# A change to a kernel

A Trainium2 kernel in raw Bass. Each change is traced through the code before it is run; then its result is given, and at the end why.

## The inputs

From the reference program:

~~~python
D_MODEL = 1024
BATCH = 1
SEQ = 2048
DEPTH = 2
DEC_BATCH = 8
DEC_SEQ = 16
PAST_LEN = 128
CHUNK = 64
N_PAST_CHUNKS = 8
PAST_BAND = N_PAST_CHUNKS * CHUNK
BAND = (N_PAST_CHUNKS + 1) * CHUNK
MIX_WIDTH = 3 * D_MODEL // 4
X_WIDTH = D_MODEL // 4
D_INNER = MIX_WIDTH + X_WIDTH
HD_A = 64
H_A = MIX_WIDTH // HD_A
REL_CLIP = 128
DK_B = 128
DV_B = 128
H_B = MIX_WIDTH // DK_B
H_X = 4
HD_X = X_WIDTH // H_X
N_MEM = 256
N_MIXERS = 2
N_A = (DEPTH + 1) // 2
N_B = DEPTH // 2
D_PROJ = 3 * MIX_WIDTH + X_WIDTH + D_INNER
EPS = 1e-6
NEG = -1e30
F32 = jnp.float32
kernel_name = 'hybrid_streaming_encoder_step'
_drawn_inputs = setup_inputs
def setup_inputs(seed: int = 0) -> dict:
    key = jax.random.key(seed)
    ks = jax.random.split(key, 18)
    band_len = min(PAST_BAND, PAST_LEN)
    def nrm(k, shape, s=1.0):
        return s * jax.random.normal(k, shape, F32)
    return {
        'x_prompt': nrm(ks[0], (BATCH, SEQ, D_MODEL)),
        'x_sample': nrm(ks[1], (DEC_BATCH, DEC_SEQ, D_MODEL)),
        'cache_a_k': nrm(ks[2], (N_A, DEC_BATCH, band_len, H_A, HD_A)),
        'cache_a_v': nrm(ks[3], (N_A, DEC_BATCH, band_len, H_A, HD_A)),
        'state_b': nrm(ks[4], (N_B, DEC_BATCH, H_B, DK_B, DV_B), 0.3),
        'cache_mem_k': nrm(ks[5], (DEPTH, DEC_BATCH, N_MEM, H_X, HD_X)),
        'cache_mem_v': nrm(ks[6], (DEPTH, DEC_BATCH, N_MEM, H_X, HD_X)),
        'mem_prompt': nrm(ks[7], (BATCH, N_MEM, D_MODEL)),
        'ln_g': 1.0 + nrm(ks[8], (DEPTH, D_MODEL), 0.02),
        'w_in': nrm(ks[9], (DEPTH, D_MODEL, D_PROJ), D_MODEL ** -0.5),
        'w_out': nrm(ks[10], (DEPTH, D_INNER, D_MODEL), D_INNER ** -0.5),
        'rel_bias_table': nrm(ks[11], (N_A, H_A, 2 * REL_CLIP + 1), 0.5),
        'lower_bounds': nrm(ks[12], (N_B, MIX_WIDTH)),
        'hgrn_norm_g': 1.0 + nrm(ks[13], (N_B, MIX_WIDTH), 0.02),
        'mem_norm_g': 1.0 + nrm(ks[14], (DEPTH, D_MODEL), 0.02),
        'w_mem_kv': nrm(ks[15], (DEPTH, D_MODEL, 2 * X_WIDTH), D_MODEL ** -0.5),
        'final_g': 1.0 + nrm(ks[16], (D_MODEL,), 0.02),
    }
def setup_inputs(seed=0):
    import zlib
    import numpy as np
    out = dict(_drawn_inputs(seed))
    spreads = {}
    factors = {'hgrn_norm_g': 6.024, 'mem_norm_g': 2.773, 'final_g': 2.858}
    for name, (base, spread) in spreads.items():
        noise = np.random.default_rng([zlib.crc32(name.encode()), seed]).standard_normal(out[name].shape)
        drawn = base * np.exp(spread * noise) if base else spread * noise
        out[name] = __import__('jax').numpy.asarray(drawn.astype(out[name].dtype))
    for name, factor in factors.items():
        out[name] = (out[name] * factor).astype(out[name].dtype)
    return out
~~~

## The kernel

This version passes the check below. Parts that the changes do not touch are left out, as marked.

~~~python
from contextlib import ExitStack
import concourse.bass as bass
from concourse import mybir
F32 = mybir.dt.float32
F32R = mybir.dt.float32r
U32 = mybir.dt.uint32
ALU = mybir.AluOpType
ACT = mybir.ActivationFunctionType
AX_X = mybir.AxisListType.X
P = 128
D = 1024
KD = D // P
# ... lines 13 to 32 left out
PASSES, TERMS, WPAIRS = NT // 4, 7, NG // 2
STEPS = TERMS * WPAIRS
ORDER = [0, 1, 2] + list(range(GG // 2, NG // 2)) + list(range(3, GG // 2))
def place(step):
    p, r = divmod(step, STEPS)
# ... lines 38 to 44 left out
def wait(eng, sem, value):
    if not (isinstance(value, int) and value <= 0):
        eng.wait_ge(sem, value)
def counted(eng, value):
    return value if isinstance(value, int) else eng.to_reg(value)
def sweep(eng, first, last, per, body):
# ... lines 51 to 53 left out
    if n > 1:
        with eng.Fori(1, n) as i:
# ... lines 56 to 82 left out
class Ahead:
# ... lines 84 to 88 left out
    def wait(self, eng):
        eng.wait_ge(self.sem, 16 * len(self.loads))
class Keep:
# ... lines 92 to 102 left out
    def widen(self, eng, ext, ext_row, h):
        eng.wait_ge(self.s_row, 16)
        eng.dma_start(ext[h:h + 1], ext_row[h:h + 1].unsqueeze(1).to_broadcast([1, P, 768])).then_inc(self.s_ext, 16)
class Early:
# ... lines 107 to 132 left out
    def left(self, eng, s_stx):
        eng.wait_ge(self.s_ko, 16 * 5)
        eng.wait_ge(self.s_last, 16)
        for i in range(2):
            eng.wait_ge(s_stx[i], 16 * (NT // 2))
# ... lines 138 to 189 left out
class Sample:
    STEPS = 4
    def __init__(self, sem, sb, far):
        self.ins = sb("sm_in", [P, 4, MIX])
# ... lines 194 to 239 left out
class Halves:
    SLOTS = TERMS + 2
    SUMS = {0: ((0, 0), (1, 1), ALU.add), 2: ((1, 0), (0, 0), ALU.subtract), 4: ((0, 1), (1, 1), ALU.subtract),
            5: ((0, 0), (0, 1), ALU.add), 6: ((1, 0), (1, 1), ALU.add)}
    PLAIN = {1: (0, 0), 3: (1, 1)}
    def __init__(self, nc, sem, l):
        self.nc, self.l = nc, l
        self.sum, self.hi, self.lo = {}, {}, {}
        self.s_raw, self.s_hi, self.s_lo, self.s_add = (sem(f"x{l}_{n}") for n in ("raw", "hi", "lo", "add"))
# ... lines 249 to 266 left out
    def source(self, p, j):
        if p == 0:
            return self.raw0[self.PLAIN[j]][:] if j in self.PLAIN else self.of(self.sum, p, j)
        return self.of(self.sum, p, j) if j == 0 else {1: self.raw[0, 0], 2: self.raw[1, 0], 3: self.raw[1, 1],
                                                       4: self.raw[0, 1], 5: self.raw[0, 0], 6: self.spare}[j]
    MADE = {0: {0: 1, 2: 2, 4: 3, 5: 4, 6: 5}, 1: {0: 1, 6: 2, 2: 3, 5: 4, 4: 5}}
    def add(self, nc, dve, p, j):
        a, b, op = self.SUMS[j]
        raw = self.raw if p else self.raw0
        if p:
            dve.wait_ge(self.s_add, 5 * p + self.MADE[1][j] - 1)
            if j == 5:
                dve.wait_ge(self.s_lo, TERMS * p + 2)
        nc.vector.tensor_tensor(self.source(p, j), raw[a][:], raw[b][:], op).then_inc(self.s_add, 1)
    def high(self, nc, act, p, j):
        if j in self.SUMS:
            act.wait_ge(self.s_add, 5 * p + self.MADE[min(p, 1)][j])
        nc.scalar.copy(self.of(self.hi, p, j), self.source(p, j)).then_inc(self.s_hi, 1)
    def low(self, nc, dve, p, j):
        dve.wait_ge(self.s_hi, TERMS * p + j + 1)
        nc.vector.tensor_tensor(self.of(self.lo, p, j), self.source(p, j), self.of(self.hi, p, j).bitcast(F32),
                                ALU.subtract).then_inc(self.s_lo, 1)
class Terms:
    SUMS = {0: ((0, 0), (1, 1), ALU.add), 1: ((1, 0), (1, 1), ALU.add), 3: ((0, 0), (0, 1), ALU.add),
            5: ((1, 0), (0, 0), ALU.subtract), 6: ((0, 1), (1, 1), ALU.subtract)}
    PLAIN = {2: (1, 1), 4: (0, 0)}
# ... lines 293 to 298 stand in the diff
        self.s_w = [sem.software(f"pj{l}_w{i}") for i in range(2)]
        self.s_dve, self.s_pool, self.s_hi, self.s_lo, self.s_mm = (sem(f"pj{l}_{n}") for n in ("wdve", "wpool", "wh", "wl", "mm"))
        self.s_tst = {j: sem(f"pj{l}_tst{j}") for j in range(TERMS)}
        self.s_tld = [sem(f"pj{l}_tld{j}") for j in range(TERMS)]
    def raws(self, buf, ahead):
        self.raw.append(buf)
        self.first.append(ahead)
        ahead.loads = [(buf[:], self.pairs[ORDER[len(self.raw) - 1]])]
    def term(self, j, sb, shadowed):
        l = self.l
        self.hi[j] = sb(f"pj{l}_wh{j}", [P, 4, P], F32R)
        with ExitStack() as shadow:
            self.sum[j] = shadowed(shadow)(f"pj{l}_wt{j}", [P, 4, P])
        self.lo[j] = sb(f"pj{l}_wl{j}", [P, 4, P], F32R)
    def raw_of(self, c, at):
        r, k = at
        return self.raw[c % 2][:, 4 * k:4 * k + 4, r * P:(r + 1) * P]
    def source(self, step):
        p, c, j = place(step)
        return self.raw_of(c, self.PLAIN[j]) if p == 0 and j in self.PLAIN else self.sum[j][:]
    def loaded(self, eng, c):
        if c < 2:
            self.first[c].wait(eng)
        else:
            eng.wait_ge(self.s_w[c % 2], 16 * (c // 2))
    def summed(self, eng, c, j):
        if j in self.ON_DVE:
            eng.wait_ge(self.s_dve, len(self.ON_DVE) * c + self.ON_DVE.index(j) + 1)
        else:
            eng.wait_ge(self.s_pool, len(self.ON_POOL) * c + self.ON_POOL.index(j) + 1)
    def add(self, nc, eng, step):
        _, c, j = place(step)
# ... lines 331 to 342 stand in the diff
    def fetch(self, sp, step):
        p, c, j = place(step)
        sp.wait_ge(self.s_mm, step - TERMS + 1)
        if p == 1:
            sp.wait_ge(self.s_tst[j], 16 * (c + 1))
        sp.dma_start(self.sum[j][:], self.tsum[c, j]).then_inc(self.s_tld[j], 16)
    def high(self, nc, act, step):
        p, c, j = place(step)
        if p > 0:
            act.wait_ge(self.s_tld[j], 16 * ((p - 1) * WPAIRS + c + 1))
        elif j in self.PLAIN:
            self.loaded(act, c)
            wait(act, self.s_mm, step - TERMS + 1)
        else:
            self.summed(act, c, j)
# ... lines 358 to 364 stand in the diff
                                       in1=self.hi[j][:].bitcast(F32), op0=ALU.mult, op1=ALU.subtract).then_inc(self.s_lo, 1)
class Room:
    WIDE = 2 * (HALF + SHALF)
    def outs(self, l, sb):
        self.out = [sb(f"pj{l}_out{i}", [P, 2, self.WIDE]) for i in range(2)]
        self.sig = sb(f"pj{l}_sig", [P, 2, self.WIDE])
    def sums(self, l, sb):
        self.ss, self.ms, self.rs = (sb(f"pj{l}_{n}", [P, 4 * (PASSES - 1)]) for n in ("ss", "ms", "rs"))
class Chain:
    def __init__(self, eng, sem):
        self.eng, self.sem, self.n = eng, sem, 0
    def __call__(self, ins):
        self.n += 1
        ins.then_inc(self.sem, 1)
        self.eng.wait_ge(self.sem, self.n)
def hybrid_encoder(nc, x_prompt, x_sample, cache_a_k, cache_a_v, state_b, cache_mem_k, cache_mem_v, mem_prompt,
                   ln_g, w_in, w_out, rel_bias_table, lower_bounds, hgrn_norm_g, mem_norm_g, w_mem_kv, final_g,
                   y_prompt, y_sample, a_k_prompt, a_v_prompt, b_state_prompt, mem_k_prompt, mem_v_prompt,
                   a_k_sample, a_v_sample, b_state_sample):
    top = ExitStack()
    with top, nc.allow_non_contiguous_dma(reason="channel vectors onto partitions, and the small bias table"):
        def dram(name, shape):
# ... lines 387 to 481 left out
def begin(nc, sem, sb_in, ps_in, v, x, w, x_of, keep):
# ... lines 483 to 509 left out
    with ExitStack() as ctx:
# ... lines 511 to 518 left out
        TP = [[ps(f"bg_tp{i}{h}", [P, 512]) for h in range(2)] for i in range(2)]
        KV = [ps(f"bg_kv{i}", [P, 512]) for i in range(4)]
        with nc.Block() as block:
# ... lines 522 to 570 left out
            def _(act):
# ... lines 572 to 592 left out
                for s in range(S_ALL):
# ... lines 594 to 598 left out
                    if s == LAST:
                        act.wait_ge(x.s_raw, x.evacuated)
                        for j in range(4):
                            x.high(nc, act, 0, j)
                            w.high(nc, act, j)
                            if j == 0:
                                values(0)
                        x.high(nc, act, 0, 4)
                        x.high(nc, act, 0, 5)
# ... lines 608 to 626 left out
            def _(dve):
# ... lines 628 to 651 left out
                for s in range(S_ALL):
# ... lines 653 to 656 left out
                    if is_mem(s):
                        t = mem_rows(s)
                        for h in range(2):
                            dve.wait_ge(s_tp, 2 * s + h + 1)
                            for l in range(DEPTH):
                                nc.vector.tensor_tensor(xT[l][:, 4 * h:4 * h + 4, t * P:(t + 1) * P],
                                                        TP[s % 2][h][:].rearrange("p (k n) -> p k n", n=P),
                                                        g_mem[:, l, 4 * h:4 * h + 4].unsqueeze(2).to_broadcast([P, 4, P]),
                                                        ALU.mult).then_inc(s_xT, 1)
                    else:
                        for h in range(2):
                            dve.wait_ge(s_tp, 2 * s + h + 1)
                            turned = TP[s % 2][h][:].rearrange("p (k n) -> p k n", n=P)
# ... lines 670 to 689 left out
                for j in range(6):
                    x.low(nc, dve, 0, j)
                for j in range(4):
                    w.low(nc, dve, j)
# ... lines 694 to 698 left out
            def _(pe):
                def tile(s):
# ... lines 701 to 706 left out
                    for k in range(KD):
                        ins = nc.tensor.transpose(TP[s % 2][k // 4][:, (k % 4) * P:(k % 4 + 1) * P],
# ... lines 709 to 742 left out
def project(nc, l, sem, ps_in, v, x, w, x_of, proj, keep, room, early, samp, opening):
    ident, g_ln, neg_half = v["ident"], v["g_ln"], v["neg_half"]
    ALL, TILES = PASSES * STEPS, 4 * (PASSES - 1)
    s_cp, s_cb, s_sig, s_post = (sem(f"pj{l}_{n}") for n in ("cp", "cb", "sig", "post"))
    s_mm = w.s_mm
# ... lines 748 to 767 left out
        return step // TERMS
    def before(q):
        p, c = divmod(q, WPAIRS)
        return sum(2 * COUNT[kind_of(i)] * (p + (i < c)) for i in range(WPAIRS))
    def each(q):
        return COUNT[kind_of(q % WPAIRS)]
    def gates_stored(q):
        return 16 * sum(1 + 2 * (i < WPAIRS) for i in range(q) if kind_of(i % WPAIRS) == forget)
    def stored(q):
        return 16 * sum(1 + 2 * (i < WPAIRS) for i in range(q % 2, q + 1, 2))
    with ExitStack() as ctx:
        ps = ps_in(ctx)
        if room is None:
            room, sb = Room(), v["sb_in"](ctx)
            with ExitStack() as shadow:
                room.last = v["sb_in"](shadow)(f"pj{l}_sig_last", [P, 2, room.WIDE])
            room.nat = [sb(f"pj{l}_nat{i}", [P, D]) for i in range(2)]
            room.outs(l, sb)
            room.junk = sb(f"pj{l}_junk", [P, D], mybir.dt.bfloat16)
            room.sums(l, sb)
        WIDE, nat, out, sig, junk, ss, ms, rs = (
            room.WIDE, room.nat, room.out, room.sig, room.junk, room.ss, room.ms, room.rs)
        sigs = [sig] * (PASSES - 1) + [sig if l else room.last]
# ... lines 791 to 797 stand in the diff
            n = x.width(p)
            at = SHALF if p else 0
            return bass.AP(out[q % 2][:].tensor, row * WIDE + (HALF + SHALF if h else at),
                           [[2 * WIDE, P], [WIDE * (step != "across") + (HALF + SHALF - at) * (step != "down"), 2], [1, n]])
        def half(q, row, h):
            return halves(q, row, h, "down")[:, 0]
        def twice(a, n):
            return a.unsqueeze(1).to_broadcast([P, 2, n])
        def row_of(q, row):
            p = q // WPAIRS
            return slice(0, WIDE) if p == 0 else slice(SHALF, SHALF + 2 * HALF)
        if not l:
            opening.stores = [stored(PASSES * WPAIRS - 2 + i) for i in range(2)]
        with nc.Block() as block:
            @block.sync
            def _(sp):
                def store(q):
                    p, c = divmod(q, WPAIRS)
                    if kind_of(c) == plain:
                        sp.wait_ge(s_cb, 4 * q + 4)
                    else:
                        sp.wait_ge(s_post, before(q) + 2 * each(q))
# ... lines 820 to 830 left out
                def load_sample(c, j):
                    tok = slice(SEQ, NTOK)
                    if (c, j) == (1, 2):
# ... lines 834 to 836 left out
                        sp.wait_ge(x.s_lo, TERMS * PASSES)
                        sp.wait_ge(s_tp, TURNED + 2 * TILES)
                        sp.wait_ge(s_mm, STEPS * (PASSES - 1))
# ... lines 840 to 850 left out
                def load_band(c, j):
                    if (c, j) == (2, 2):
                        for i in range(2):
                            sp.wait_ge(s_st[i], stored(WPAIRS - 2 + i))
                        sp.wait_ge(x.s_lo, TERMS * PASSES)
                        sp.wait_ge(s_mm, STEPS * (PASSES - 1))
# ... lines 857 to 867 left out
                else:
                    w.keep(sp, 2)
                    w.keep(sp, 4)
                w.keep(sp, 5)
                w.keep(sp, 6)
                for t in range(ALL + 2 * TERMS):
                    step = t - 1 + TERMS
                    if t >= 1 and STEPS <= step < ALL:
                        w.fetch(sp, step)
                    step = t - 3 + TERMS
                    if t >= 3 and step < STEPS:
                        w.keep(sp, step)
                    if t >= 9 and (t - 9) % TERMS == 0 and pair(t - 9) < PASSES * WPAIRS and not each(pair(t - 9)):
                        store(pair(t - 9))
                    if t >= 11 and (t - 11) % TERMS == 0 and pair(t - 11) < PASSES * WPAIRS and each(pair(t - 11)):
                        store(pair(t - 11))
                    if l and place(t)[0] == PASSES - 1:
                        load_sample(*place(t)[1:])
                    if not l and place(t)[0] == PASSES - 1:
                        load_band(*place(t)[1:])
            @block.gpsimd
            def _(pool):
# ... lines 890 to 896 stand in the diff
                def load_tile(i):
                    if i == 0 and l:
                        pool.wait_ge(s_tp, TURNED)
                    wait(pool, s_tp, TURNED + 2 * (i - 1) if i > 1 else 0)
                    pool.dma_start(nat[i % 2][:], x_of(4 + i)).then_inc(s_in[i % 2], 16)
                if l:
                    early.left(pool, v["s_stx"])
                for j in w.ON_POOL:
                    w.add(nc, pool, j)
                for t in range(ALL):
                    step = t - 1 + TERMS
                    if t >= 1 and step < STEPS and step % TERMS in w.ON_POOL:
                        w.add(nc, pool, step)
                    p, c, j = place(t)
                    if l == 0 and (p, c, j) == (PASSES - 1, 4, 0):
                        pool.wait_ge(s_rs, TILES)
                        pool.wait_ge(s_xn, TILES)
                        pool.wait_ge(s_post, before((PASSES - 1) * WPAIRS))
                        opening.blank(nc)
                    if p == 0 and j == 2 and c + 2 < WPAIRS:
                        load_raw(c + 2)
                    if p < PASSES - 1:
# ... lines 919 to 925 left out
            def _(act):
                def copy(step):
                    q, j = divmod(step, TERMS)
                    n = x.width(q // WPAIRS)
                    act.wait_ge(s_mm, step + 1)
                    if j == 0:
                        if q >= 2:
                            act.wait_ge(s_st[q % 2], stored(q - 2))
                        nc.scalar.copy(halves(q, 0, 0, "both"), twice(BANK[0][:, 0:n], n)).then_inc(s_cp, 1)
                    else:
                        row, h = (1, 0) if j == 1 else (0, 1)
                        nc.scalar.copy(half(q, row, h), BANK[j][:, 0:n]).then_inc(s_cp, 1)
# ... lines 938 to 953 left out
                def evacuate(i, kh):
                    p, r = divmod(i, 4)
                    act.wait_ge(s_tp, TURNED + 2 * i + kh + 1)
                    act.wait_ge(x.s_lo, TERMS * (p + 1))
                    for k in range(4):
                        ins = nc.scalar.mul(x.raw[kh, r // 2][:, k, (r % 2) * P:(r % 2 + 1) * P], TP[:, k * P:(k + 1) * P],
                                            g_ln[:, l, 4 * kh + k:4 * kh + k + 1])
                        ins.then_inc(x.s_raw, 1) if k == 3 else None
                def first_half(n):
                    i, kh = TURNS[n]
                    act.wait_ge(s_tp, n + 1)
                    for k in range(4):
                        ins = nc.scalar.mul(x.raw0[kh, (i - 1) // 2][:, k, place_of(i)], SPACE[n % 8][:, k * P:(k + 1) * P],
                                            g_ln[:, l, 4 * kh + k:4 * kh + k + 1])
                    ins.then_inc(s_rawa, 1)
                if l == 0:
                    w.high(nc, act, 4)
                    act.wait_ge(x.s_raw, x.evacuated)
                    x.high(nc, act, 0, 6)
                    w.high(nc, act, 5)
                    w.high(nc, act, 6)
                else:
                    early.left(act, v["s_stx"])
                    for n in range(len(TURNS)):
# ... lines 978 to 993 stand in the diff
                        w.high(nc, act, step)
                    for row, lag in ((1, 8), (0, 9)):
                        q, r = divmod(t - lag, TERMS)
                        if r == 0 and 0 <= q < PASSES * WPAIRS and each(q):
                            sigmoid(q, row)
                    p, c, j = place(t)
                    if p < PASSES - 1:
                        if c in (1, 3, 5, 7) and j == 1:
                            square(4 * p + c // 2)
                        if c in (2, 4, 6, 8) and j == 3:
                            evacuate(4 * p + c // 2 - 1, 0)
                        if c in (3, 5, 7, 9) and j == 0:
                            evacuate(4 * p + c // 2 - 1, 1)
                        if (c, j) in ((9, 6), (10, 2)):
                            x.high(nc, act, p + 1, c - 9)
                        for at, term in ((2, 2), (3, 3), (4, 4), (5, 5), (6, 6)):
                            if (c, j) == (WPAIRS - 1, at):
                                act.wait_ge(s_mm, STEPS * (p + 1) - TERMS + term - 1)
                                x.high(nc, act, p + 1, term)
                    if l and p == PASSES - 1 and j == 5 and 6 <= c < 6 + samp.STEPS:
                        samp.carry(nc, act, c - 5)
            @block.vector
            def _(dve):
                def combine(step):
                    q, j = divmod(step, TERMS)
                    n = x.width(q // WPAIRS)
                    dve.wait_ge(s_mm, step + 1)
                    if j == 2:
                        dve.wait_ge(s_cp, 3 * q + 2)
                        to, what, op = halves(q, 0, 0, "down"), twice(BANK[2][:, 0:n], n), ALU.add
                    if j == 3:
                        dve.wait_ge(s_cp, 3 * q + 3)
                        dve.wait_ge(s_cb, 4 * q + 1)
                        to, what, op = halves(q, 0, 0, "both"), B52[:, :, 0:n], ALU.subtract
                    if j == 4:
                        dve.wait_ge(s_cb, 4 * q + 2)
                        to, what, op = halves(q, 0, 1, "down"), twice(BANK[4][:, 0:n], n), ALU.add
                    if j == 6:
                        dve.wait_ge(s_cb, 4 * q + 3)
                        to, what, op = halves(q, 0, 0, "both"), B76[:, :, 0:n], ALU.add
# ... lines 1034 to 1046 left out
                def first_half(n):
                    i, kh = TURNS[n]
                    dve.wait_ge(s_tp, n + 1)
                    turned = SPACE[n % 8].rearrange("p (k n) -> p k n", n=P)
                    gain = g_ln[:, l, 4 * kh:4 * kh + 4].unsqueeze(2)
                    if i == 0:
                        for h, at in enumerate((0, HALF)):
                            nc.vector.tensor_tensor(x.raw0[kh, h][:, :, at:at + SHALF], turned[:, :, h * SHALF:(h + 1) * SHALF],
                                                    gain.to_broadcast([P, 4, SHALF]), ALU.mult).then_inc(x.s_raw, 1)
                    else:
                        nc.vector.tensor_tensor(x.raw0[kh, (i - 1) // 2][:, :, place_of(i)], turned, gain.to_broadcast([P, 4, P]), ALU.mult
                                                ).then_inc(x.s_raw, 1)
                if l == 0:
                    w.low(nc, dve, 4)
                    x.add(nc, dve, 0, 6)
                    x.low(nc, dve, 0, 6)
                    w.low(nc, dve, 5)
                    w.low(nc, dve, 6)
                else:
                    early.left(dve, v["s_stx"])
                    for n in (0, 1, 3, 4):
                        first_half(n)
                    dve.wait_ge(x.s_raw, 6)
                    dve.wait_ge(s_rawa, 2)
                    x.add(nc, dve, 0, 0)
                    w.add(nc, dve, 0)
# ... lines 1073 to 1107 stand in the diff
                        w.low(nc, dve, step)
                    for row, lag in ((1, 9), (0, 10)):
                        q, r = divmod(t - lag, TERMS)
                        if r == 0 and 0 <= q < PASSES * WPAIRS and each(q):
                            gated(q, row)
                    p, c, j = place(t)
                    if p < PASSES - 1:
                        i = 4 * p + c // 2
                        if c in (1, 3, 5, 7) and j == 3:
                            dve.wait_ge(s_sq, i + 1)
                            nc.vector.tensor_scalar(ms[:, i:i + 1], ss[:, i:i + 1], 1.0 / D, EPS, ALU.mult, ALU.add).then_inc(s_ms, 1)
                        if c in (1, 3, 5, 7) and j == 6:
                            dve.wait_ge(s_rs, i + 1)
                            nc.vector.tensor_scalar(nat[i % 2][:], nat[i % 2][:], rs[:, i:i + 1], None, ALU.mult).then_inc(s_xn, 1)
                        for at, term in (((9, 4), 0), ((10, 0), 6), ((10, 5), 2), ((11, 5), 5), ((12, 1), 4)):
                            if (c, j) == at:
                                dve.wait_ge(x.s_raw, RAWS + 8 * (p + 1))
                                if l == 0 and p == 0 and term == 0:
                                    dve.wait_ge(keep.s_out, 128)
                                    dve.wait_ge(keep.s_row, 16)
                                x.add(nc, dve, p + 1, term)
                        for at, term in (((10, 2), 0), ((11, 1), 1)):
                            if (c, j) == at:
                                x.low(nc, dve, p + 1, term)
                        for at, term in ((3, 2), (4, 3), (5, 4), (6, 5)):
                            if (c, j) == (WPAIRS - 1, at):
                                x.low(nc, dve, p + 1, term)
                    if 0 < p < PASSES and (c, j) == (0, 0):
                        x.low(nc, dve, p, 6)
                    if l and p == PASSES - 1 and (c, j) == (5, 5):
                        samp.product(nc, dve)
                    if l and p == PASSES - 1 and j == 5 and 6 <= c < 6 + samp.STEPS:
                        samp.step(nc, dve, c - 5)
            @block.tensor
            def _(pe):
                def turn(i, kh):
                    pe.wait_ge(s_xn, i + 1)
                    if i or kh:
                        pe.wait_ge(x.s_raw, RAWS + 2 * i + kh)
                    elif l:
                        pe.wait_ge(x.s_raw, RAWS)
                        pe.wait_ge(s_rawa, len(ON_ACT))
                    for k in range(4):
                        at = (4 * kh + k) * P
                        ins = nc.tensor.transpose(TP[:, k * P:(k + 1) * P], nat[i % 2][:, at:at + P], ident[:])
                    ins.then_inc(s_tp, 1)
                def first_turn(n):
                    i, kh = TURNS[n]
                    pe.wait_ge(early.s_xn, i + 1)
                    if n == 8:
                        pe.wait_ge(x.s_raw, 2)
                    if n == 9:
                        pe.wait_ge(x.s_raw, 3)
                    for k in range(4):
                        at = (4 * kh + k) * P
                        ins = nc.tensor.transpose(SPACE[n % 8][:, k * P:(k + 1) * P], early.x[i][:, at:at + P], ident[:])
                    ins.then_inc(s_tp, 1)
                if l:
                    for n in range(len(TURNS)):
                        first_turn(n)
# ... lines 1168 to 1181 stand in the diff
                    ins.then_inc(s_mm, 1)
                    if p < PASSES - 1 and c in (2, 4, 6, 8) and j in (1, 5):
                        turn(4 * p + c // 2 - 1, j // 4)
class Next:
    MASKED, BLK = 6, P // 4
    def __init__(self, sem, sb):
        self.q, self.f, self.k = (sb(f"hg_{n}", [P, MIX]) for n in ("q", "f", "k"))
        self.vT = sb("hg_vT", [P, MG, P])
        self.gate = sb("hg_gate", [P, KD, P])
        self.xq = sb("hg_xq", [P, 2, P])
        self.masks = sb("hg_masks", [P, self.MASKED, P])
        self.own = sb("hg_own", [P, self.MASKED, self.BLK])
        self.s_ldt, self.s_ldv, self.s_ldq, self.s_ldg = (sem(f"hg_{n}") for n in ("ldt", "ldv", "ldq", "ldg"))
    @staticmethod
    def cols(proj, g, n, t):
        return proj[g:g + n, :, t * P:(t + 1) * P].rearrange("g p n -> p g n")
    def load_values(self, sp, proj, t):
        sp.dma_start(self.vT[:], self.cols(proj, GV, MG, t)).then_inc(self.s_ldv, 16)
    def load_queries(self, sp, proj, t):
        sp.dma_start(self.xq[:], self.cols(proj, GX, 2, t)).then_inc(self.s_ldq, 16)
    def load_tile(self, sp, proj, kgate, t):
        for buf, src in ((self.q, self.cols(proj, GQ, MG, t)), (self.f, self.cols(proj, GK, MG, t)), (self.k, self.cols(kgate, 0, MG, t))):
# ... lines 1204 to 1208 left out
def sample_mix(nc, sem, sb_in, sb_far_in, ps_in, v, o_s, woh, wol, samp, ahead):
# ... lines 1210 to 1222 left out
    with ExitStack() as ctx:
# ... lines 1224 to 1246 left out
        TP = [ps(f"sm_TP{i}", [P, 512]) for i in range(2)]
# ... lines 1248 to 1258 left out
        with nc.Block() as block:
# ... lines 1260 to 1320 left out
            def _(pe):
# ... lines 1322 to 1335 left out
                def six(src, s_done):
                    for c in range(2):
                        for h, hs, at in heads_of(c):
                            ins = nc.tensor.transpose(TP[c][:, at], src[:, hs], ident[:])
                    ins.then_inc(s_done, 1)
                def keys_turn(b):
# ... lines 1342 to 1347 left out
                    for g in range(2):
                        for t in range(2):
                            at = (2 * g + t) * P
                            ins = nc.tensor.transpose(TP[b % 2][:, at:at + P], raw[:, 2 * b + t, g * P:(g + 1) * P], ident[:])
# ... lines 1352 to 1365 left out
                def turn(u):
# ... lines 1367 to 1369 left out
                    for i in range(4):
                        ins = nc.tensor.transpose(TP[u % 2][:, i * P:(i + 1) * P], se[u][:, i * P:(i + 1) * P], ident[:])
# ... lines 1372 to 1528 left out
            def _(act):
                def keys_copy(b):
                    act.wait_ge(s_kt, b + 1)
                    nc.scalar.copy(kT[:, :, 2 * P * b:2 * P * (b + 1)], TP[b % 2][:].rearrange("p (g n) -> p g n", g=2)).then_inc(s_ke, 1)
                def six_copy(dst, s_turned, s_done):
                    act.wait_ge(s_turned, 1)
                    for c in range(2):
                        nc.scalar.copy(dst[:, 384 * c:384 * c + 384], TP[c][:, 0:384]).then_inc(s_done, 1)
# ... lines 1537 to 1540 left out
                def probs(u):
                    act.wait_ge(s_xt, u + 1)
                    nc.scalar.copy(pt[u][:], TP[u % 2][:]).then_inc(s_xp, 1)
# ... lines 1544 to 1583 left out
def prompt_band(nc, l, sem, sb_in, sb_far_in, ps_in, v, early, opening):
# ... lines 1585 to 1606 left out
    with ExitStack() as ctx:
# ... lines 1608 to 1636 left out
        TP = ps("pb_TP", [P, 1024])
# ... lines 1638 to 1680 left out
        with nc.Block() as block:
# ... lines 1682 to 1835 left out
            def _(pe):
# ... lines 1837 to 1903 left out
                def turn(u, h):
                    T, p = step(u)
                    n = tiles_of(T, p)
                    low = low_of(n)
# ... lines 1908 to 1919 left out
                    for i in range(n):
                        at = i * P if i < low else 512 + (i - low) * P
                        ins = nc.tensor.transpose(TP[:, at:at + P], se[u % 2][h][:, i * P:(i + 1) * P], ident[:])
                    if h:
                        at = 512 + (n - low) * P
                        ins = nc.tensor.transpose(TP[:, at:at + P], rb[u % 2][:], ident[:])
# ... lines 1926 to 1974 left out
                def six(src):
                    for g in range(MG):
                        at = (g % 3) * P + 512 * (g // 3)
                        ins = nc.tensor.transpose(TP[:, at:at + P], src(g), ident[:])
# ... lines 1979 to 2044 left out
            def _(dve):
# ... lines 2046 to 2069 left out
                def high(u, h):
                    T, p = step(u)
                    n = tiles_of(T, p)
                    low = low_of(n)
                    dve.wait_ge(s_tp, 2 * u + h + 1)
                    if h:
                        wait(dve, s_gr, u)
                    width = (n - low + h) * P
                    if width:
                        ins = nc.vector.tensor_copy(pt[h][:, low * P:low * P + width], TP[:, 512:512 + width])
                    else:
                        ins = nc.vector.memset(pt[h][:, BAND:BAND + 1], 0.0)
                    ins.then_inc(s_evd, 1)
# ... lines 2083 to 2092 left out
                def values_high(T):
# ... lines 2094 to 2096 left out
                    nc.vector.tensor_copy(vring[:, T % RING, 384:MIX], TP[:, 512:896]).then_inc(s_vd, 1)
                def keys_out_high(n, dst):
                    dve.wait_ge(s_tk, n + 1)
                    nc.vector.tensor_copy(dst[:, 384:MIX], TP[:, 512:896]).then_inc(s_tkd, 1)
# ... lines 2101 to 2117 left out
                def add(job, half):
                    dve.wait_ge(s_op, 2 * job + half + 1)
                    dve.wait_ge(s_ldx[job % 2], 16 * (job // 2 + 1))
                    cs = slice(half * 512, half * 512 + 512)
                    nc.vector.tensor_tensor(xt[job % 2][:, cs], xt[job % 2][:, cs], OP[:], ALU.add).then_inc(s_xadd, 1)
# ... lines 2123 to 2134 left out
                for u in range(U_ALL):
                    T, p = step(u)
                    high(u, 0)
# ... lines 2138 to 2142 left out
                    high(u, 1)
# ... lines 2144 to 2170 left out
            def _(act):
# ... lines 2172 to 2181 left out
                def low(u, h):
                    T, p = step(u)
                    at = low_of(tiles_of(T, p)) * P
                    act.wait_ge(s_tp, 2 * u + h + 1)
                    nc.scalar.copy(pt[h][:, 0:at], TP[:, 0:at]).then_inc(s_eva, 1)
# ... lines 2187 to 2195 left out
                def values_low(T):
# ... lines 2197 to 2199 left out
                    nc.scalar.copy(vring[:, T % RING, 0:384], TP[:, 0:384]).then_inc(s_va, 1)
                def keys_out_low(n, dst):
# ... lines 2202 to 2204 left out
                    nc.scalar.copy(dst[:, 0:384], TP[:, 0:384]).then_inc(s_tka, 1)
# ... lines 2206 to 2225 left out
                for u in range(U_ALL):
                    T, p = step(u)
                    low(u, 0)
# ... lines 2229 to 2232 left out
                    low(u, 1)
# ... lines 2234 to 2247 left out
def prompt_hgrn(nc, l, sem, sb_in, ps_in, v, o_s, woh, wol, ahead):
    ident, proj, mem_kT, mem_v, neg_half = (v[n] for n in ("ident", "proj", "mem_kT", "mem_v", "neg_half"))
    LEVELS, MASKED, STEPS, CHUNKS, LATE, BLK = 8, Next.MASKED, 7, 2 * KD, 11, Next.BLK
# ... lines 2251 to 2256 left out
    s_q1, s_st, s_ca, s_lv, s_cp, s_c6, s_c7, s_full, s_low = (
        sem(f"hg_{n}") for n in ("q1", "st", "ca", "lv", "cp", "c6", "c7", "full", "low"))
# ... lines 2259 to 2265 left out
    with ExitStack() as ctx:
# ... lines 2267 to 2291 left out
        TP = ps("hg_TP", [P, 1024])
# ... lines 2293 to 2316 left out
        with nc.Block() as block:
            @block.sync
            def _(sp):
# ... lines 2320 to 2325 left out
                def load_tile(t):
                    sp.wait_ge(s_lv, LEVELS * (t - 1) + 2)
                    sp.wait_ge(s_st, STEPS * (t - 1) + 1)
                    sp.wait_ge(s_ca, STEPS * (t - 1) + 1)
# ... lines 2330 to 2399 left out
            def _(pe):
# ... lines 2401 to 2415 left out
                def level(t, i):
# ... lines 2417 to 2421 left out
                    else:
                        pe.wait_ge(s_st, STEPS * t + i - 1)
                        pe.wait_ge(s_ca, STEPS * t + i - 1)
# ... lines 2425 to 2442 left out
                def turn_values(t):
# ... lines 2444 to 2449 left out
                    for h in range(MG):
                        at = (h % 3) * P + 512 * (h // 3)
                        ins = nc.tensor.transpose(TP[:, at:at + P], tT[:, h], ident[:])
                    ins.then_inc(s_tv, 1)
                def turn_outputs(job, c):
                    if job:
# ... lines 2456 to 2458 left out
                        for i in range(H3):
                            at = (H3 * c + i) * P
                            ins = nc.tensor.transpose(TP[:, 512 * c + i * P:512 * c + (i + 1) * P], o[:, at:at + P], ident[:])
                    else:
                        for i in range(4):
                            g = GROUPS[4 * c + i]
                            ins = nc.tensor.transpose(TP[:, 512 * c + i * P:512 * c + (i + 1) * P], o_s[:, g * P:(g + 1) * P], ident[:])
# ... lines 2466 to 2491 left out
                def cross_turn(t):
                    pe.wait_ge(s_y, 2 * t + 2)
                    for c in range(2):
                        pe.wait_ge(s_exp, HX * t + HX)
                        for i in range(4):
                            at = 512 * c + i * P
                            ins = nc.tensor.transpose(TP[:, at:at + P], se[:, at:at + P], ident[:])
# ... lines 2499 to 2509 left out
                def turn_keys(t):
                    pe.wait_ge(s_st, STEPS * t + STEPS)
                    pe.wait_ge(s_ca, STEPS * t + STEPS)
# ... lines 2513 to 2515 left out
                    for c in range(2):
                        for h, hs, at in heads_of(c):
                            nc.tensor.transpose(TP[:, 512 * c + at.start:512 * c + at.stop], km[128][:, hs], ident[:])
                        nc.tensor.transpose(TP[:, 512 * c + 384:512 * c + 512], rb[:, 2 * c:2 * c + 2].rearrange("p h n -> p (h n)"),
# ... lines 2520 to 2580 left out
            def _(dve):
# ... lines 2582 to 2597 left out
                def gate(job, c):
# ... lines 2599 to 2601 left out
                    if job == 0:
                        nc.vector.tensor_tensor(y[c][:], TP[:, 512 * c:512 * c + 512], g, ALU.mult).then_inc(s_y, 1)
                        return
                    nc.vector.tensor_tensor(y[c][:, 0:384], TP[:, 512 * c:512 * c + 384], g[:, 0:384], ALU.mult)
# ... lines 2606 to 2612 left out
                def add(job, half):
                    dve.wait_ge(s_op, 2 * job + half + 1)
                    dve.wait_ge(s_ldx[job % 2], 16 * (job // 2 + 1))
                    cs = slice(half * 512, half * 512 + 512)
                    nc.vector.tensor_tensor(xt[job % 2][:, cs], xt[job % 2][:, cs], OP[:], ALU.add).then_inc(s_xadd, 1)
# ... lines 2618 to 2630 left out
                def step(t, i):
                    m = 1 << (i - 1)
                    if i == 1:
                        dve.wait_ge(s_q1, t + 1)
                        wait(dve, s_ca, STEPS * t)
                    else:
                        dve.wait_ge(s_st, STEPS * t + i - 1)
                        dve.wait_ge(s_ca, STEPS * t + i - 1)
# ... lines 2639 to 2733 left out
            def _(act):
                def carry(t, i):
# ... lines 2736 to 2738 left out
                    else:
                        act.wait_ge(s_st, STEPS * t + i - 1)
                        act.wait_ge(s_ca, STEPS * t + i - 1)
                    nc.scalar.copy(two(qm[2 * m], m)[:, :, 0], two(qm[m], m)[:, :, 0])
                    nc.scalar.copy(two(km[2 * m], m)[:, :, 1], two(km[m], m)[:, :, 1]).then_inc(s_ca, 1)
                def values(t):
                    act.wait_ge(s_tv, t + 1)
                    nc.scalar.copy(inat[t % 2][:, 0:384], TP[:, 0:384]).then_inc(s_ia, 1)
                    nc.scalar.copy(inat[t % 2][:, 384:MIX], TP[:, 512:896]).then_inc(s_id, 1)
                def keys(t):
                    for c in range(2):
                        act.wait_ge(s_kn, 2 * t + c + 1)
                        wait(act, s_gm, 2 * t)
                        nc.scalar.copy(knat[:, c], TP[:, 512 * c:512 * c + 512]).then_inc(s_knd if c else s_kna, 1)
                def probs(t):
                    for c in range(2):
                        act.wait_ge(s_xt, 2 * t + c + 1)
                        nc.scalar.copy(pt[:, 512 * c:512 * c + 512], TP[:, 512 * c:512 * c + 512]).then_inc(s_xd if c else s_xa, 1)
# ... lines 2757 to 2847 left out
~~~

## The check

Each version is built for the chip and then run in the instruction-level simulator with its race detector on. The run must end, and the outputs must be finite and agree with the reference within bounds. A version can fail by a data race, a semaphore race, a deadlock, NaN or inf, wrong values, a read of memory that it has not written, or a refusal by the build. The simulator fills memory that was never written with NaN and refuses most reads of bytes that still belong to an earlier tile.

## Change 1, to the kernel above

~~~diff
--- before.py
+++ after.py
@@ -293,6 +293,7 @@
     ON_DVE, ON_POOL = (0, 1, 3), (5, 6)
     def __init__(self, sem, l, w_in, tsum):
         self.l, self.tsum = l, tsum
+        self.whole = 2 * TERMS * l
         self.pairs = w_in[l].rearrange("(k p) (c n) -> c p k n", p=P, n=2 * P)
         self.raw, self.first = [], []
         self.hi, self.lo, self.sum = {}, {}, {}
@@ -331,12 +332,16 @@
         a, b, op = self.SUMS[j]
         self.loaded(eng, c)
         wait(eng, self.s_mm, step - TERMS + 1)
+        if TERMS <= step < self.whole + TERMS:
+            eng.wait_ge(self.s_tst[j], 16 * c)
         on, done = (nc.vector, self.s_dve) if j in self.ON_DVE else (nc.gpsimd, self.s_pool)
         on.tensor_tensor(self.sum[j][:], self.raw_of(c, a), self.raw_of(c, b), op).then_inc(done, 1)
     def keep(self, sp, step):
         _, c, j = place(step)
         if j in self.PLAIN:
             self.loaded(sp, c)
+            if TERMS <= step < self.whole + TERMS:
+                sp.wait_ge(self.s_tst[j], 16 * c)
         else:
             self.summed(sp, c, j)
         sp.dma_start(self.tsum[c, j], self.source(step)).then_inc(self.s_tst[j], 16)
@@ -358,7 +363,7 @@
         nc.scalar.mul(self.hi[j][:], self.source(step), scale_of(c, self.l)).then_inc(self.s_hi, 1)
     def low(self, nc, dve, step):
         p, c, j = place(step)
-        dve.wait_ge(self.s_hi, step + 1)
+        dve.wait_ge(self.s_hi, step + 1 - self.whole)
         if p == 0 and j in self.SUMS:
             dve.wait_ge(self.s_tst[j], 16 * (c + 1))
         nc.vector.scalar_tensor_tensor(out=self.lo[j][:], in0=self.source(step), scalar=scale_of(c, self.l),
@@ -791,7 +796,7 @@
         B1, B3, B4 = (ps(f"pj{l}_acc{i}", [P, 512]) for i in (1, 3, 4))
         B52, B76 = (ps(f"pj{l}_acc{i}", [P, 2, 512]) for i in (52, 76))
         TP = ps(f"pj{l}_tp", [P, 512])
-        SPACE = [B1[:], B3[:], B4[:], B52[:, 0], B52[:, 1], B76[:, 0], B76[:, 1], TP[:]]
+        SPACE = [B76[:, 0], B76[:, 1], B1[:], B52[:, 1], B4[:], B52[:, 0], TP[:], B3[:]]
         BANK = [B1[:], B52[:, 1], B4[:], B52[:, 0], B3[:], B76[:, 1], B76[:, 0]]
         def halves(q, row, h, step):
             p = q // WPAIRS
@@ -890,7 +895,10 @@
                 def load_raw(c):
                     pool.wait_ge(w.s_dve, len(w.ON_DVE) * (c - 1))
                     pool.wait_ge(w.s_pool, len(w.ON_POOL) * (c - 1))
-                    pool.wait_ge(w.s_lo, TERMS * (c - 2) + 5)
+                    if TERMS * (c - 2) < w.whole:
+                        pool.wait_ge(w.s_mm, TERMS * (c - 2) + 5)
+                    else:
+                        pool.wait_ge(w.s_lo, TERMS * (c - 2) + 5 - w.whole)
                     for j in w.PLAIN:
                         pool.wait_ge(w.s_tst[j], 16 * (c - 1))
                     pool.dma_start(w.raw[c % 2][:], w.pairs[ORDER[c]]).then_inc(w.s_w[c % 2], 16)
@@ -978,16 +986,17 @@
                         if TURNS[n] in ON_ACT:
                             first_half(n)
                     act.wait_ge(s_rawa, len(ON_ACT))
-                    for j in range(TERMS):
-                        x.high(nc, act, 0, j)
-                        w.high(nc, act, j)
+                    x.high(nc, act, 0, 0)
+                    x.high(nc, act, 0, 1)
                 for t in range(ALL + 2 * TERMS):
                     if l == 0 and STEPS <= t < STEPS + TERMS * HA and t % TERMS == 2:
                         keep.widen(act, v["ext"], v["ext_row"], (t - STEPS) // TERMS)
                     if t >= 1 and t - 1 < ALL and (t - 1) % TERMS in (0, 1, 3):
                         copy(t - 1)
+                    if l and 1 < t < TERMS:
+                        x.high(nc, act, 0, t)
                     step = t - 2 + TERMS
-                    if t >= 2 and step < STEPS:
+                    if t >= 2 and w.whole <= step < STEPS:
                         w.high(nc, act, step)
                     step = t - 3 + TERMS
                     if STEPS <= step < ALL:
@@ -1073,35 +1082,24 @@
                     first_half(6)
                     first_half(8)
                     w.add(nc, dve, 1)
-                    w.add(nc, dve, 3)
-                    x.low(nc, dve, 0, 0)
                     dve.wait_ge(x.s_raw, 8)
                     dve.wait_ge(s_rawa, len(ON_ACT))
                     x.add(nc, dve, 0, 2)
-                    w.low(nc, dve, 0)
-                    x.low(nc, dve, 0, 1)
-                    w.low(nc, dve, 1)
-                    x.low(nc, dve, 0, 2)
+                    w.add(nc, dve, 3)
                     x.add(nc, dve, 0, 4)
-                    w.low(nc, dve, 2)
-                    x.low(nc, dve, 0, 3)
-                    w.low(nc, dve, 3)
                     x.add(nc, dve, 0, 5)
-                    x.low(nc, dve, 0, 4)
-                    w.low(nc, dve, 4)
                     x.add(nc, dve, 0, 6)
-                    x.low(nc, dve, 0, 5)
-                    w.low(nc, dve, 5)
-                    x.low(nc, dve, 0, 6)
-                    w.low(nc, dve, 6)
                 for t in range(ALL + 2 * TERMS):
                     if t >= 1 and t - 1 < ALL and (t - 1) % TERMS in (2, 3, 4, 6):
                         combine(t - 1)
                     step = t - 1 + TERMS
                     if t >= 1 and step < STEPS and step % TERMS in w.ON_DVE:
                         w.add(nc, dve, step)
+                    if TERMS < t <= w.whole:
+                        dve.wait_ge(s_mm, t)
+                        x.low(nc, dve, 0, t - TERMS - 1)
                     step = t - 5 + TERMS
-                    if t >= 5 and step < STEPS:
+                    if t >= 5 and w.whole <= step < STEPS:
                         w.low(nc, dve, step)
                     step = t - 4 + TERMS
                     if STEPS <= step < ALL:
@@ -1168,14 +1166,26 @@
                 for step in range(ALL):
                     p, c, j = place(step)
                     q, n = pair(step), x.width(p)
-                    pe.wait_ge(w.s_lo, step + 1)
-                    if c == 0:
-                        pe.wait_ge(x.s_lo, TERMS * p + j + 1)
+                    if step < w.whole:
+                        if j in w.PLAIN:
+                            w.loaded(pe, c)
+                        else:
+                            w.summed(pe, c, j)
+                        if c == 0 and j in x.SUMS:
+                            pe.wait_ge(x.s_add, x.MADE[0][j])
+                    else:
+                        pe.wait_ge(w.s_lo, step + 1 - w.whole)
+                        if c == (w.whole // TERMS if p == 0 else 0):
+                            pe.wait_ge(x.s_lo, TERMS * p + j + 1)
                     if j == 0 or j == 3:
                         wait(pe, s_cp, 3 * (q - 1) + (1 if j == 0 else 3))
                     if q and j:
                         pe.wait_ge(s_cb, 4 * (q - 1) + (2, 1, 2, 3, 4, 4)[j - 1])
                     for k in range(4):
+                        if step < w.whole:
+                            ins = nc.tensor.matmul(BANK[j][:, 0:n], w.source(step)[:, k], x.source(0, j)[:, k],
+                                                   start=(k == 0), stop=(k == 3))
+                            continue
                         for i, (a, y) in enumerate(((w.hi, x.hi), (w.lo, x.hi), (w.hi, x.lo))):
                             ins = nc.tensor.matmul(BANK[j][:, 0:n], a[j][:, k], x.of(y, p, j)[:, k],
                                                    start=(k == 0 and i == 0), stop=(k == 3 and i == 2))
~~~

### Trace

1. The diff, in order.
   - `Terms` gains `self.whole = 2 * TERMS * l`: 0 in layer 0, 14 in layer 1.
   - `add` and `keep` gain a wait on `s_tst[j]` for steps 7 to 20 in layer 1.
   - `low` rebases its `s_hi` wait by `whole`.
   - `SPACE` is permuted over the same eight PSUM banks.
   - `load_raw` takes `s_mm` or a rebased `s_lo`.
   - ACT keeps `x.high` 0 and 1 up front, moves 2 to 6 into t = 2..6, and starts `w.high` at step 14.
   - DVE does only adds up front, runs `x.low(0, t-8)` at t = 8..14, and starts `w.low` at step 14.
   - PE, for steps 0..13, multiplies `w.source` by `x.source` in plain fp32, one matmul per k.

2. Layer 0. With `whole` 0, `TERMS <= step < TERMS` is empty, `step < w.whole` is never true and `TERMS < t <= 0` is empty. `c == 0` is kept for `x.s_lo`, and `load_raw` takes the old branch. Nothing moves there.

3. Are the fp32 weights ready for PE? Step 0 waits `s_dve >= 1`, step 1 `>= 2`, step 3 `>= 3`, steps 5 and 6 `s_pool >= 1, 2`; plain 2 and 4 use `loaded(pe, 0)`. Step 7 needs `s_dve >= 4`, made by DVE at t = 1. Step 12 needs `s_pool >= 3`, made by Pool at t = 6. Steps 9 and 11 use `loaded(pe, 1)`. Each read has its producer.

4. Are the fp32 activations ready? `x.MADE[0]` is {0:1, 2:2, 4:3, 5:4, 6:5}, and DVE adds in the order 0, 2, 4, 5, 6. Plain terms 1 and 3 have no wait of their own. They read `raw0[(0,0)]` and `raw0[(1,1)]`, which are exactly the operands of sum 0. PE waited for `s_add >= 1` at step 0, and DVE issued that add after `s_raw >= 6` and `s_rawa >= 2`. Covered by transitivity.

5. Does a matmul write a PSUM bank still being evacuated? The new map, by turn:
   - step 0, B1, turn 2 (ACT);
   - step 1, B52[1], turn 3 (DVE);
   - step 2, B4, turn 4 (DVE);
   - step 3, B52[0], turn 5 (ACT);
   - step 4, B3, turn 7 (ACT);
   - step 5, B76[1], turns 1 and 9;
   - step 6, B76[0], turns 0 and 8.

   DVE runs halves 0, 1, 3, 4 before `x.add(0,0)`, and the printed DVE set 0, 1, 3, 4, 6, 8 leaves 2, 5, 7, 9 for ACT. `s_rawa >= 2` therefore covers turns 2 and 5. Steps 4, 5 and 6 need `s_add >= 3, 4, 5`, all after `s_rawa >= len(ON_ACT)` and halves 6 and 8. The Trainium skill's PSUM page makes a collision a matter of bank and quadrant; every pair here is ordered. TP holds turn 6, and `turn(0, 0)` waits on all halves. The reuse waits for n = 8 and 9 still name turns 0 and 1.

6. `Terms.term` frees the `sum[j]` allocation before making `lo[j]`, so they may share bytes. Does a low destroy a sum that PE or a store still reads? No w low runs before step 14. `w.low(14)` waits `s_hi >= 1` and `s_tst[0] >= 48`. Its high waited for add 14, which waited `s_mm >= 8`, so matmul 7 has finished with `sum[0]`. This closes.

7. Do adds overwrite a sum being stored? Formerly PE's `s_lo` wait implied the store. Now add(7) waits `s_mm >= 1` and `s_tst[0] >= 16`; add(20) waits `s_mm >= 14` and `s_tst[6] >= 32`. Add(21) waits `s_mm >= 15`, which implies `w.low(14)` and so `s_tst[0] >= 48`. The boundary at `whole + TERMS` is right.

8. Semaphore race on `s_tst`? Keep(9) waits `s_tst[2] >= 16`, keep(16) `>= 32`, so consecutive plain stores are serialised in the altered range. Summed terms are serialised through `add`. From step 21 on the `s_lo` chain is back as before.

9. Does a raw refill hit a reader? At t = 2, `load_raw(2)` waits `s_mm >= 5`: steps 2 and 4, the direct readers of `raw[0]`, are done, and `s_dve >= 3`, `s_pool >= 2` cover the adds. At t = 9, `load_raw(3)` waits `s_mm >= 12`, so step 11 is done. `load_raw(4)` waits `s_lo >= 5`, lows 14 to 18. Plain stores are covered by `s_tst`.

10. Does `x.low` overwrite what PE reads? If `x.lo` j shares bytes with the sum, the last PE reader of source j in fp32 is step 7 + j. At t = 8 + j DVE waits `s_mm >= 8 + j`, which includes it. The last trip, t = 14, waits `s_mm >= 14` and makes low 6. `lo[j]` cannot hold a later source, because earlier code read that source after writing it. The slot map in lines 249 to 266 is left out, but layer 0's `x.high` 0 to 5 ran in `begin` without a wait on any low, so there those hi tiles share nothing with live sources; that the same holds in layer 1 is likely, not shown. High 6 has no such witness in print; nothing shown contradicts it. `evacuate` first runs at t = 17 and waits `x.s_lo >= 7`.

11. Steps 14 onward. PE waits `w.s_lo >= step - 13`, and at c = 2 `x.s_lo >= j + 1`, up to 7. Highs are in the ACT queue at t = 2..6, so both parts exist. In passes 1 to 3 `c == 0` applies, with TERMS * p + j + 1. ACT's first `w.high(14)` is at t = 9, DVE's first `w.low(14)` at t = 12.

12. Can this deadlock? DVE at t = 14 needs matmul 13, which needs add 13 (Pool, t = 7) and `s_cb >= 4`, from combine(6) at DVE t = 7. `w.low(14)` at DVE t = 12 needs keep(14) on SP at t = 10; SP may first do `store(0)` at t = 9 only on `s_cb >= 4`, or at t = 11 on `s_post`, made at DVE t = 10. Pool at t = 9 needs matmul 11, whose adds are all earlier. No cycle.

13. Values and legality. Both operands are F32 [P,128] and [P, n]; pass 0 sources have the width of the hi copies. One product replaces hi·hi + lo·hi + hi·lo, with start at k = 0 and stop at k = 3. The fp32 path omits `scale_of(c, l)`; lines 38 to 44 are left out. It would matter only if pairs 0 and 1 of layer 1 have a factor other than 1. These are early columns of the layer without softmax attention in its mixer, so a factor of 1 is plausible, not shown.

14. Forecast: every moved access has an ordering line. The riskiest is the in-place `x.low` against PE's fp32 reads, closed by `dve.wait_ge(s_mm, t)`. The residual doubt is the omitted scale. A pass is expected.

Verdict before the run: it passes the check (chance of passing: 82 in 100).

### Result

The version passed the check. It also gave the right result on a Trainium2 chip.

## Why change 1 passed

A near version failed with a data race:

~~~text
RaceCondition: Single-core race (core 0)
WRITE(x1_lo0) without proper synchronization with prior op READ(x1_sum0) which is PE instruction #8994, but this WRITE is only synchronized with PE instructions through #8985.
Prior Instruction I-26338 :  PE Matmult wait:S[pj1_cp]>=1 out=[dt.float32@pj1_acc1_set:[[512, 128], [1, 320]]] in=[dt.float32@x1_sum0_set:[[1280, 128], [1, 320]], dt.float32@pj1_wt0_set:[[512, 128], [1, 128]]] start_tensor_calc=True stop_tensor_calc=False tile_size=(128, 128) tile_position=(0, 0) 
[cut]
~~~

From that version to this one:

~~~diff
--- before.py
+++ after.py
@@ -1096,7 +1096,7 @@
                     if t >= 1 and step < STEPS and step % TERMS in w.ON_DVE:
                         w.add(nc, dve, step)
-                    if l and TERMS <= t + 1 < 2 * TERMS:
-                        dve.wait_ge(s_mm, t + 2 - TERMS)
-                        x.low(nc, dve, 0, t + 1 - TERMS)
+                    if TERMS < t <= w.whole:
+                        dve.wait_ge(s_mm, t)
+                        x.low(nc, dve, 0, t - TERMS - 1)
                     step = t - 5 + TERMS
                     if t >= 5 and w.whole <= step < STEPS:
~~~

The place most easily broken is the low part of the activations, which lands on bytes PE still reads. The message shows that a write to `x1_lo0` hits `x1_sum0`. With `self.whole = 2 * TERMS * l` equal to 14 in layer 1, PE reads `x.source(0, j)` twice: at step j and again at step 7 + j.

The kernel holds `x.low(nc, dve, 0, t - TERMS - 1)` behind `dve.wait_ge(s_mm, t)`. At t = 8 that is low 0 after eight completed steps, step 7 among them; at t = 14 it is low 6 after all fourteen.

The near version waited only `t + 2 - TERMS`. Low 0 came at t = 6 behind `s_mm >= 1`, covering step 0 but not step 7. Its strongest earlier DVE wait was combine(4), `s_mm >= 5`. Steps 5 and 6 hold four matmuls each, so step 7's first matmul is the ninth after step 4, which fits #8994 against #8985. The named reader waits `pj1_cp>=1` and writes `pj1_acc1` from `x1_sum0` and `pj1_wt0`: step 7, first k.

The deciding rule is that the last reader must finish before its bytes are rewritten. The reads and counts come from the code, the overlap from the message.

The trace in hindsight. The forecast was right. Step 10 decided it: it took step 7 + j as the last fp32 reader and matched it to `dve.wait_ge(s_mm, t)` at t = 8 + j. One clause of step 12 is wrong without harm: a `store(0)` at t = 11 comes after keep(14), which SP issues at t = 10, so only a store at t = 9 can stand before it; the absence of a cycle is unaffected. Step 10 could not see the slot map and left high 6 without a witness; the clean race check settles that for this build. Step 13 guessed that the omitted `scale_of(c, l)` is 1 for the first two pairs of layer 1; the passing values show the omission stays within bounds, and the chip run also gave the right result. Step 5 inferred ACT's turns 2, 5, 7 and 9 from the printed DVE calls, as `TURNS` and `ON_ACT` are left out; the pass agrees.

To carry over. When a change makes a matmul read a source tile directly for several weight pairs, find that tile's last reader across all the pairs and check that the write sharing its bytes waits for that step, not for the first use.
